# A change to a kernel

A Trainium2 kernel in Tile. Each change is traced through the code before it is run; then its result is given, and at the end why.

## The inputs

From the reference program:

~~~python
D_MODEL = 1024
BATCH = 1
SEQ = 1024
DEPTH = 1
CONV_DIM = D_MODEL
CONV_KERNEL = 31
SSM_EXPAND = 2
SSM_DIM = SSM_EXPAND * D_MODEL
SSM_HEAD_DIM = 64
SSM_HEADS = SSM_DIM // SSM_HEAD_DIM
SSM_GROUPS = 4
SSM_STATE = 128
SSM_CONV = 4
SSM_CHUNK = 128
SSM_BC = 2 * SSM_GROUPS * SSM_STATE
FFN_DIM = 2816
FFN_CONV = 3
DN_ALPHA = (2 * DEPTH) ** 0.25
DN_BETA = (8 * DEPTH) ** -0.25
LN_EPS = 1e-5
RMS_EPS = 1e-5
IN_SIZES = (2 * CONV_DIM, SSM_DIM, SSM_DIM + SSM_BC, SSM_HEADS, D_MODEL, D_MODEL)
IN_DIM = sum(IN_SIZES)
kernel_name = "hybrid_conformer_ssd_deepnorm"
_drawn_inputs = setup_inputs
def setup_inputs(seed: int = 0) -> dict:
    key = jax.random.key(seed)
    ks = jax.random.split(key, 32)
    f32 = jnp.float32
    nrm = lambda k, shape, s: (jax.random.normal(k, shape, f32) * s).astype(f32)
    gain = lambda k, shape: 1.0 + 0.05 * jax.random.normal(k, shape, f32)
    small = lambda k, shape: 0.02 * jax.random.normal(k, shape, f32)
    dt0 = jnp.exp(jax.random.uniform(ks[12], (DEPTH, SSM_HEADS), f32)
                  * (math.log(0.1) - math.log(0.001)) + math.log(0.001))
    return {
        "x": jax.random.normal(ks[0], (BATCH, SEQ, D_MODEL), f32),
        "ln_in_g": gain(ks[1], (D_MODEL,)),
        "ln_in_b": small(ks[2], (D_MODEL,)),
        "w_in": nrm(ks[3], (DEPTH, D_MODEL, IN_DIM), D_MODEL ** -0.5),
        "conv_dw_w": nrm(ks[4], (DEPTH, CONV_KERNEL, CONV_DIM), CONV_KERNEL ** -0.5),
        "conv_dw_b": small(ks[5], (DEPTH, CONV_DIM)),
        "conv_ln_g": gain(ks[6], (DEPTH, CONV_DIM)),
        "conv_ln_b": small(ks[7], (DEPTH, CONV_DIM)),
        "w_conv_out": nrm(ks[8], (DEPTH, CONV_DIM, D_MODEL), DN_BETA * CONV_DIM ** -0.5),
        "ssm_conv_w": nrm(ks[9], (DEPTH, SSM_CONV, SSM_DIM + SSM_BC), SSM_CONV ** -0.5),
        "ssm_conv_b": small(ks[10], (DEPTH, SSM_DIM + SSM_BC)),
        "ssm_dt_bias": dt0 + jnp.log(-jnp.expm1(-dt0)),
        "ssm_a_log": jnp.log(jax.random.uniform(ks[13], (DEPTH, SSM_HEADS), f32, 1.0, 16.0)),
        "ssm_d": gain(ks[14], (DEPTH, SSM_HEADS)),
        "ssm_norm_w": gain(ks[15], (DEPTH, SSM_DIM)),
        "w_ssm_out": nrm(ks[16], (DEPTH, SSM_DIM, D_MODEL), DN_BETA * SSM_DIM ** -0.5),
        "w_o": nrm(ks[17], (DEPTH, D_MODEL, D_MODEL), DN_BETA * D_MODEL ** -0.5),
        "ln1_g": gain(ks[18], (DEPTH, D_MODEL)),
        "ln1_b": small(ks[19], (DEPTH, D_MODEL)),
        "w_ffn_up": nrm(ks[20], (DEPTH, D_MODEL, 2 * FFN_DIM), DN_BETA * D_MODEL ** -0.5),
        "ffn_dw_w": nrm(ks[21], (DEPTH, FFN_CONV, 2 * FFN_DIM), FFN_CONV ** -0.5),
        "ffn_dw_b": small(ks[22], (DEPTH, 2 * FFN_DIM)),
        "w_ffn_down": nrm(ks[23], (DEPTH, FFN_DIM, D_MODEL), DN_BETA * FFN_DIM ** -0.5),
        "ln2_g": gain(ks[24], (DEPTH, D_MODEL)),
        "ln2_b": small(ks[25], (DEPTH, D_MODEL)),
    }
def setup_inputs(seed=0):
    import zlib
    import numpy as np
    out = dict(_drawn_inputs(seed))
    spreads = {}
    factors = {'ln_in_b': 2.68,
     'conv_dw_b': 8.0,
     'conv_ln_g': 8.0,
     'conv_ln_b': 43.425,
     'ssm_conv_b': 8.0,
     'ssm_d': 8.0,
     'ssm_norm_w': 6.706,
     'ln1_b': 2.833,
     'ffn_dw_b': 8.0,
     'ln2_b': 2.812}
    for name, (base, spread) in spreads.items():
        noise = np.random.default_rng([zlib.crc32(name.encode()), seed]).standard_normal(out[name].shape)
        drawn = base * np.exp(spread * noise) if base else spread * noise
        out[name] = __import__('jax').numpy.asarray(drawn.astype(out[name].dtype))
    for name, factor in factors.items():
        out[name] = (out[name] * factor).astype(out[name].dtype)
    return out
~~~

## The kernel

This version passes the check below. Parts that the changes do not touch are left out, as marked.

~~~python
from contextlib import ExitStack
import concourse.bass as bass
import concourse.tile as tile
from concourse import mybir
from concourse.masks import make_identity, make_lower_triangular, make_upper_triangular
from concourse._compat import with_exitstack
F32 = mybir.dt.float32
F32R = mybir.dt.float32r
AF = mybir.ActivationFunctionType
ALU = mybir.AluOpType
AX = mybir.AxisListType
PSUM = bass.MemoryType.PSUM
DRAM = bass.MemoryType.DRAM
P = 128
D = 1024
T = 1024
HALF = 512
KD = D // P
FF = 2816
NF = FF // P
KC = 31
LEAD = 8
HEADS = 32
GROUPS = 4
HP = 64
ALPHA = 2.0 ** 0.25
EPS = 1e-5
PC_DTB = 0
PC_CW = 1
PC_CB = PC_CW + 8 * KC
PC_LG = PC_CB + 8
PC_LB = PC_LG + 8
PC_SW = PC_LB + 8
PC_SB = PC_SW + 24 * 4
PC_FW = PC_SB + 24
PC_FB = PC_FW + 44 * 3
PC_N = PC_FB + 44
RW_ING, RW_INB, RW_1G, RW_1B, RW_2G, RW_2B = (i * D for i in range(6))
RW_AL = 6 * D
RW_N = RW_AL + HEADS
CT_A, CT_G, CT_X, CT_B, CT_C, CT_DT, CT_GA, CT_GB = 0, 8, 16, 32, 36, 40, 41, 49
CT_N = 57
# ... lines 43 to 57 left out
):
    nc = tc.nc
    V, A, G, TE, SY = nc.vector, nc.scalar, nc.gpsimd, nc.tensor, nc.sync
    def pool(name, bufs=1, **kw):
        return tc.tile_pool(name=name, bufs=bufs, reuse_waits="tile", **kw)
    const = ctx.enter_context(tc.tile_pool(name="const", bufs=1))
    big = ctx.enter_context(tc.tile_pool(name="big", bufs=2))
    wst = ctx.enter_context(tc.tile_pool(name="wst", bufs=3))
    wsp = ctx.enter_context(tc.tile_pool(name="wsp", bufs=3))
    dram = ctx.enter_context(tc.tile_pool(name="scr", bufs=1, space=DRAM))
    pacc = ctx.enter_context(tc.tile_pool(name="pacc", bufs=4, space=PSUM))
    psm = ctx.enter_context(tc.tile_pool(name="psm", bufs=4, space=PSUM))
    n_ps = [0]
    def bank(which):
        n_ps[0] += 1
        pl, tag = (pacc, "acc") if which else (psm, "sm")
        return pl.tile([P, 512], F32, tag=tag, name=f"{tag}{n_ps[0]}")
    ident = const.tile([P, P], F32, name="ident")
    make_identity(nc, ident)
    edge = ctx.enter_context(pool("edge", side="right"))
    edge.tile([P, 56], F32, name="edge")
    mean_stack = ExitStack()
    mean_w = mean_stack.enter_context(pool("mean", side="right")).tile([P, P], F32, name="mean_w")
# ... lines 81 to 83 left out
    upper = statep.tile([P, P], F32, name="upper")
    make_upper_triangular(nc, upper, 1.0, diag=True)
    later = statep.tile([P, P], F32, name="later")
    make_lower_triangular(nc, later, 1.0, diag=False)
    ones = statep.tile([P, P], F32, name="ones")
    V.memset(ones, 1.0)
    eps = const.tile([P, 1], F32, name="eps")
    V.memset(eps, EPS)
    pc = const.tile([P, PC_N + 88], F32, name="pc")
    a_log = statep.tile([P, HEADS], F32, name="a_log")
    nskip = statep.tile([P, 2, 16], F32, name="nskip")
    pick = statep.tile([P, 4, 4], F32, name="pick")
# ... lines 96 to 98 left out
    u_halo = statep.tile([P, 24, 3], F32, name="u_halo")
    G.memset(u_halo, 0.0)
    v_halo = statep.tile([P, 8, KC - 1], F32, name="v_halo")
    G.memset(v_halo, 0.0)
    fold = statep.tile([2 * HEADS, HEADS], F32, name="fold")
    V.tensor_add(fold, ident[: 2 * HEADS, :HEADS], ident[: 2 * HEADS, HEADS : 2 * HEADS])
    states = [statep.tile([P, HALF], F32, name=f"state{g}") for g in range(GROUPS)]
    dts = [statep.tile([P, 4, HEADS], F32, name=n) for n in ("dtv", "wds")]
    edc = statep.tile([P, 2, 4, HEADS], F32, name="edc")
    cums = statep.tile([P, 4, HEADS], F32, name="cums")
    h_scr = [dram.tile([HALF, D], F32, name=f"h_scr{i}") for i in range(2)]
    h1_scr = dram.tile([T, D], F32, name="h1_scr")
    first_scr = [dram.tile([2, P, HALF], F32, name=f"first_scr{j}") for j in range(LEAD)]
    NK = NF // 2
    b11_scr = [dram.tile([P, HALF], F32, name=f"b11_scr{k}") for k in range(NK)]
    b2_scr, t32_scr, t41_scr = (
        [dram.tile([P, T], F32, name=f"{n}_scr{k}") for k in range(NK)] for n in ("b2", "t32", "t41")
    )
    c_scr = [dram.tile([8, P, HALF], F32, name=f"c_scr{i}") for i in range(2)]
    g_scr = [dram.tile([8, P, HALF], F32, name=f"g_scr{i}") for i in range(2)]
    e_scr = [dram.tile([HEADS, HALF], F32, name=f"e_scr{i}") for i in range(2)]
    cum_scr = [dram.tile([GROUPS, 4, 8, P], F32, name=f"cum_scr{i}") for i in range(2)]
    r_scr = [dram.tile([GROUPS, HALF], F32, name=f"r_scr{i}") for i in range(2)]
    y_scr = [dram.tile([8, P, HALF], F32, name=f"y_scr{i}") for i in range(2)]
    def weights(src, name, pl=None, eng=None, bufs=None):
        with tc.high_priority(offset=4000):
            st = wst.tile([P, D], F32, tag="st", name=f"st_{name}")
            SY.dma_start(st, src)
            w = (pl or wsp).tile([P, 2, D], F32R, tag="w", bufs=bufs, name=f"w_{name}")
            A.copy(w[:, 0, :], st)
            (eng or V).tensor_tensor(
                out=w[:, 1, :], in0=st, in1=w[:, 0, :].bitcast(F32), op=ALU.subtract
            )
        return w
    def weights_side_by_side(src, name):
        with tc.high_priority(offset=4000):
            st = wst.tile([P, D], F32, tag="st", name=f"st_{name}")
            SY.dma_start(st, src)
            w = wsp.tile([P, 2, D], F32R, tag="w", name=f"w_{name}")
            sv = st.rearrange("p (k c) -> p k c", k=KD)[:, :, :HEADS]
            wv = w[:, 0, : KD * 2 * HEADS].rearrange("p (k c) -> p k c", k=KD)
            hi, lo = wv[:, :, :HEADS], wv[:, :, HEADS:]
            A.copy(hi, sv)
            V.tensor_tensor(out=lo, in0=sv, in1=hi.bitcast(F32), op=ALU.subtract)
        return wv
    def big_tile(name):
        return big.tile([P, 2, KD, HALF], F32R, tag="big", name=name)
    def mm3(ps, wa, xa, start, stop, more=False):
        TE.matmul(ps, wa(0), xa(0), start=start, stop=False, skip_group_check=more)
        TE.matmul(ps, wa(0), xa(1), start=False, stop=False, skip_group_check=more)
        TE.matmul(ps, wa(1), xa(0), start=False, stop=stop, skip_group_check=more)
    def project(ps, w, xs):
        for k in range(KD):
            mm3(
                ps,
                lambda i: w[:, i, k * P : (k + 1) * P],
                lambda i: xs[:, i, k, :],
                k == 0,
                k == KD - 1,
            )
    def split_to(dst, j, src):
        A.copy(dst[:, 0, j, :], src)
        V.tensor_tensor(
            out=dst[:, 1, j, :], in0=src, in1=dst[:, 0, j, :].bitcast(F32), op=ALU.subtract
        )
    def transpose_to(dst, src, t, k0, n):
        for q in range(0, n, 4):
            pt = bank(0)
            for i in range(4):
                TE.transpose(
                    pt[:, i * P : (i + 1) * P], src[:, (q + i) * P : (q + i + 1) * P], ident
                )
            pv = pt.rearrange("p (k t) -> p k t", k=4)
            hi = dst[:, 0, k0 + q : k0 + q + 4, t * P : (t + 1) * P]
            lo = dst[:, 1, k0 + q : k0 + q + 4, t * P : (t + 1) * P]
            A.copy(hi, pv)
            V.tensor_tensor(out=lo, in0=pv, in1=hi.bitcast(F32), op=ALU.subtract)
    def row(pl, start, n, name, tag=None):
        r = pl.tile([P, n], F32, tag=tag or name, name=name)
        SY.dma_start(r, prow[start : start + n].partition_broadcast(P))
        return r
    def ln_part(pl, t, st, q):
        V.bn_stats(out=st[:, q, :], in_=t[:, q * 512 : (q + 1) * 512])
    def ln_stats(pl, tiles, name, sts=None):
        n = len(tiles)
        mv = pl.tile([P, n, 2], F32, tag="ln_mv", bufs=2, name=f"mv_{name}")
        rs = pl.tile([P, n], F32, tag="ln_rs", bufs=2, name=f"rs_{name}")
        for i, t in enumerate(tiles):
            if sts:
                st = sts[i]
            else:
                st = pl.tile([P, 2, 6], F32, tag="ln_st", bufs=2, name=f"st_{name}{i}")
                for q in range(2):
                    ln_part(pl, t, st, q)
            V.bn_aggr(out=mv[:, i, :], in_=st)
        A.activation(out=rs, in_=mv[:, :, 1], func=AF.Sqrt, bias=eps)
        V.reciprocal(out=rs, in_=rs)
        return mv, rs
    def ln_stats_act(pl, t, name):
        work = pl.tile([P, D], F32, tag="ln_work", name=f"work_{name}")
        mv = pl.tile([P, 1, 2], F32, tag="ln_mv", bufs=2, name=f"mv_{name}")
        rs = pl.tile([P, 1], F32, tag="ln_rs", bufs=2, name=f"rs_{name}")
        mean, var = mv[:, 0, 0:1], mv[:, 0, 1:2]
        A.activation(out=work, in_=t, func=AF.Identity, accum_out=var)
        A.mul(mean, var, -1.0 / D)
        A.activation(out=work, in_=t, func=AF.Square, bias=mean, accum_out=var)
        A.activation(out=rs, in_=var, func=AF.Sqrt, bias=eps, scale=1.0 / D)
        V.reciprocal(out=rs, in_=rs)
        return mv, rs
    def ln_apply(t, mv, rs, i, g, b, op=ALU.subtract):
        V.scalar_tensor_tensor(
            out=t, in0=t, scalar=mv[:, i, 0:1], in1=g, op0=op, op1=ALU.mult
        )
        V.scalar_tensor_tensor(
            out=t, in0=t, scalar=rs[:, i : i + 1], in1=b, op0=ALU.mult, op1=ALU.add
        )
    def ln_in(hh):
        hT = big_tile(f"hT{hh}")
        with pool(f"lnin{hh}", side="right") as pl:
            first = hh == 0
            xts, gb = [], []
            with tc.high_priority(offset=6000):
                for t in range(4):
                    xt = pl.tile([P, D], F32, tag="x", bufs=4, name=f"x{hh}_{t}")
                    r0 = hh * HALF + t * P
                    SY.dma_start(xt, x[r0 : r0 + P, :])
                    xts.append(xt)
                    if first and t == 1:
                        gb = [row(pl, RW_ING, D, "in_g"), row(pl, RW_INB, D, "in_b")]
            if not first:
                gb = [row(pl, RW_ING, D, "in_g"), row(pl, RW_INB, D, "in_b")]
            if first:
                SY.dma_start(pc[:, :PC_N], pcol[:, :PC_N])
                SY.dma_start(a_log, prow[RW_AL : RW_AL + HEADS].partition_broadcast(P))
                SY.dma_start(nskip.rearrange("p i k -> p (i k)"), pcol[:, PC_N:])
            for t, xt in enumerate(xts):
                with tc.high_priority(offset=(6000 - 1000 * (t // 2)) if first else 0):
                    if first and t >= 2:
                        mv, rs = ln_stats_act(pl, xt, f"in{hh}_{t}")
                        ln_apply(xt, mv, rs, 0, *gb, op=ALU.add)
                    else:
                        mv, rs = ln_stats(pl, [xt], f"in{hh}_{t}")
                        ln_apply(xt, mv, rs, 0, *gb)
                    SY.dma_start(h_scr[hh][t * P : (t + 1) * P, :], xt)
                    transpose_to(hT, xt, t, 0, KD)
        return hT
    def time_steps(pl, hh, ps):
        n2 = 2 * HEADS
        dtc = pl.tile([n2, HALF], F32, tag="yo", bufs=2, name=f"dtc{hh}")
        A.activation(
            out=dtc, in_=ps[:n2, :], func=AF.Identity, bias=pc[:n2, PC_DTB : PC_DTB + 1]
        )
        pt = bank(0)
        for c in range(4):
            TE.matmul(
                pt[:, c * HEADS : (c + 1) * HEADS],
                dtc[:, c * P : (c + 1) * P],
                fold,
                start=True,
                stop=True,
            )
        n = 4 * HEADS
        dtv, wds = (d.rearrange("p c h -> p (c h)") for d in dts)
        work = pl.tile([P, 8 * P], F32, tag="m", bufs=2, name=f"sp{hh}")
        v, s, s2, q, a = (work[:, i * n : (i + 1) * n] for i in range(5))
        ea = work[:, 5 * n : 6 * n + HEADS]
        e = ea[:, :n]
        V.tensor_scalar_mul(ea[:, n:], a_log, -1.0)
        V.tensor_copy(v, pt[:, :n])
        A.activation(out=e, in_=v, func=AF.Abs)
        A.activation(out=ea, in_=ea, func=AF.Exp, scale=-1.0)
        V.tensor_scalar_add(s, e, 2.0)
        V.reciprocal(out=s, in_=s)
# ... lines 272 to 280 left out
        V.scalar_tensor_tensor(out=q, in0=q, scalar=1.0, in1=s, op0=ALU.add, op1=ALU.mult)
        V.tensor_scalar_max(v, v, 0.0)
        V.scalar_tensor_tensor(out=dtv, in0=q, scalar=2.0, in1=v, op0=ALU.mult, op1=ALU.add)
        V.scalar_tensor_tensor(
            out=a.rearrange("p (c h) -> p c h", c=4),
            in0=dts[0],
            scalar=-1.0,
            in1=ea[:, n:].unsqueeze(1).to_broadcast([P, 4, HEADS]),
            op0=ALU.mult,
            op1=ALU.mult,
        )
        pa = bank(0)
        for c in range(4):
            TE.matmul(
                pa[:HEADS, c * P : (c + 1) * P],
                a[:, c * HEADS : (c + 1) * HEADS],
                upper,
                start=True,
                stop=True,
            )
        eh = pl.tile([HEADS, HALF], F32, tag="yo", bufs=2, name=f"sp_eh{hh}")
        cum = pl.tile([HEADS, HALF], F32, tag="xsd", name=f"sp_cum{hh}")
        A.activation(out=eh, in_=pa[:HEADS], func=AF.Exp)
        V.tensor_copy(cum, pa[:HEADS])
        for g in range(GROUPS):
            G.dma_start(
# ... lines 307 to 309 left out
        G.dma_start(e_scr[hh], eh)
        pc_t = bank(0)
        for c in range(4):
            TE.matmul(
                pc_t[:, c * HEADS : (c + 1) * HEADS],
                cum[:, c * P : (c + 1) * P],
                ident[:HEADS, :HEADS],
                start=True,
                stop=True,
            )
        V.tensor_copy(cums.rearrange("p c h -> p (c h)"), pc_t[:, :n])
        pe = bank(0)
        for i, m in enumerate((later, ones)):
            TE.matmul(pe[:, i * n : (i + 1) * n], m, a, start=True, stop=True)
        ev = edc.rearrange("p i c h -> p (i c h)")
        A.activation(out=ev, in_=pe[:, : 2 * n], func=AF.Exp)
        V.tensor_mul(wds, dtv, edc[:, 0].rearrange("p c h -> p (c h)"))
    def column(hh, hT, ct):
        ps = bank(1)
        project(ps, weights(wcol[ct], f"c{hh}_{ct}"), hT)
        return ps
    def first_columns(hh, hT, cts):
        wd = weights_side_by_side(wcol[cts[0]], f"c{hh}_{cts[0]}")
        ws = [weights(wcol[ct], f"c{hh}_{ct}", eng=None if hh else G) for ct in cts[1:]]
        pss = [bank(1) for _ in cts]
        for q in range(2):
            ts = slice(q * 256, (q + 1) * 256)
            for j in range(2):
                for k in range(KD):
                    TE.matmul(
                        pss[0][: 2 * HEADS, ts],
                        wd[:, k, :],
                        hT[:, j, k, ts],
                        start=j == 0 and k == 0,
                        stop=j == 1 and k == KD - 1,
                    )
            for w, ps in zip(ws, pss[1:]):
                for n, (i, j) in enumerate(((0, 0), (1, 0), (0, 1))):
                    for k in range(KD):
                        TE.matmul(
                            ps[:, ts],
                            w[:, i, k * P : (k + 1) * P],
                            hT[:, j, k, ts],
                            start=n == 0 and k == 0,
                            stop=n == 2 and k == KD - 1,
                        )
        return pss
    def conv4(pl, hh, ps, j):
        u = pl.tile([P, HALF + 3], F32, tag="u", bufs=3, name=f"u{hh}_{j}")
        o = pl.tile([P, HALF], F32, tag="xbc", bufs=12, name=f"xbc{hh}_{j}")
        wc = PC_SW + j * 4
        A.copy(u[:, 3:], ps)
        A.copy(u[:, :3], u_halo[:, j, :])
        A.activation(out=o, in_=ps, func=AF.Identity, scale=pc[:, wc + 3 : wc + 4])
        for k in range(3):
            V.scalar_tensor_tensor(
                out=o,
                in0=u[:, k : k + HALF],
                scalar=pc[:, wc + k : wc + k + 1],
                in1=o,
                op0=ALU.mult,
                op1=ALU.add,
            )
        if hh == 0:
            A.copy(u_halo[:, j, :], u[:, HALF : HALF + 3])
        A.activation(out=o, in_=o, func=AF.Silu, bias=pc[:, PC_SB + j : PC_SB + j + 1])
        return o
    def glu(pl, hh, hT, i):
        pa, pg = bank(1), bank(1)
        wa = weights(wcol[CT_A + i], f"ga{hh}_{i}")
        project(pa, wa, hT)
        wg = weights(wcol[CT_G + i], f"gg{hh}_{i}")
        project(pg, wg, hT)
        v = pl.tile([P, HALF + KC - 1], F32, tag="v", bufs=4, name=f"v{hh}_{i}")
        s = pl.tile([P, HALF], F32, tag="sig", name=f"sig{hh}_{i}")
        A.activation(out=s, in_=pg, func=AF.Sigmoid)
        A.copy(v[:, : KC - 1], v_halo[:, i, :])
        V.tensor_mul(v[:, KC - 1 :], pa, s)
        if hh == 0:
            A.copy(v_halo[:, i, :], v[:, HALF:])
        return v
    def conv31(pl, hh, vs):
        accs = {}
        for i, v in vs:
            wc = PC_CW + i * KC
            c = pl.tile([P, HALF], F32, tag="c", bufs=2, name=f"c{hh}_{i}")
# ... lines 396 to 414 left out
        for i, _ in vs:
            SY.dma_start(c_scr[hh][i], accs[i])
    def z_gate(pl, hh, hT, g):
        zs = []
        for i in range(0, 4, 2):
            pss = [bank(1) for _ in range(2)]
            for k, ps in enumerate(pss):
                project(ps, weights(wz[4 * g + i + k], f"z{hh}_{g}_{i + k}"), hT)
            for k, ps in enumerate(pss):
                z = pl.tile([P, HALF], F32, tag="zs", bufs=5, name=f"zs{hh}_{g}_{i + k}")
                A.activation(out=z, in_=ps, func=AF.Silu)
                zs.append(z)
        return zs
    def ssd_group(pl, hh, g, xT, BT, CT, gate):
        S = states[g]
        h8 = slice(8 * g, 8 * g + 8)
        acc = pl.tile([P, 4, HALF], F32, tag="ys", name=f"ys{hh}_{g}")
        ev = e_scr[hh].rearrange("(g i j) t -> g j i t", j=2, i=4)
        for j in range(2):
            G.dma_start(acc[j * HP : (j + 1) * HP], ev[g, j].partition_broadcast(HP))
        def heads(t):
            return t.rearrange("p (h q) -> p h q", h=8)
        def per_head(t):
            return t.unsqueeze(2).to_broadcast([P, 8, HP])
        def by_tile(t):
            return t.rearrange("p (i t) -> p i t", i=4)
        for c in range(4):
# ... lines 442 to 449 left out
            if not last:
                TE.transpose(pb[:, :P], BT[:, cs], ident)
                bt = pl.tile([P, P], F32, tag="bt", name=f"bt{nm}")
                A.copy(bt, pb[:, :P])
            TE.matmul(pb[:, P : 2 * P], BT[:, cs], CT[:, cs], start=True, stop=True)
            m = pl.tile([P, 8, P], F32, tag="m", bufs=2, name=f"m{nm}")
# ... lines 456 to 466 left out
            cbm = pl.tile([P, P], F32, tag="cbm", name=f"cbm{nm}")
            V.tensor_mul(cbm, pb[:, P : 2 * P], upper)
            xs = pl.tile([P, HALF], F32, tag="xs", name=f"xs{nm}")
# ... lines 470 to 472 left out
            if not last:
                xsd = pl.tile([P, HALF], F32, tag="xsd", name=f"xsd{nm}")
# ... lines 475 to 477 left out
            V.tensor_tensor(out=m, in0=m, in1=cbm.unsqueeze(1).to_broadcast([P, 8, P]), op=ALU.mult)
            if not first:
                po = bank(0)
                for i in range(4):
                    ts = slice(i * P, (i + 1) * P)
                    TE.matmul(po[:, ts], S[:, ts], CT[:, cs], start=True, stop=True)
                V.tensor_tensor(out=acc[:, :, cs], in0=by_tile(po), in1=acc[:, :, cs], op=ALU.mult)
            if not last:
                pn = bank(0)
                TE.matmul(pn, bt, xsd, start=True, stop=True)
                if first:
                    V.tensor_copy(S, pn)
                else:
                    V.tensor_tensor(
                        out=heads(S), in0=heads(S), in1=per_head(edc[:, 1, c, h8]), op=ALU.mult
                    )
                    V.tensor_add(S, S, pn)
            py = bank(0)
            for h in range(8):
                TE.matmul(
# ... lines 498 to 502 left out
                )
            if first:
                A.copy(acc[:, :, cs], by_tile(py))
            else:
                V.tensor_tensor(out=acc[:, :, cs], in0=acc[:, :, cs], in1=by_tile(py), op=ALU.add)
        zs = gate()
        ss = pl.tile([P, HALF], F32, tag="ss", name=f"ss{hh}_{g}")
        for i, y in enumerate(xT):
# ... lines 511 to 518 left out
            else:
                sq = pl.tile([P, HALF], F32, tag="yo", bufs=2, name=f"sq{hh}_{g}_{i}")
                A.activation(out=sq, in_=y, func=AF.Square)
                V.tensor_add(ss, ss, sq)
        def normed(yT):
            pm = bank(0)
            for c in range(4):
                TE.matmul(
# ... lines 527 to 529 left out
            r = pl.tile([4, P], F32, tag="rr", name=f"rr{hh}_{g}")
# ... lines 531 to 534 left out
            G.dma_start(ss, rd.partition_broadcast(P))
            for i, y in enumerate(xT):
                k = 4 * g + i
                V.scalar_tensor_tensor(
                    out=y, in0=y, scalar=nskip[:, 0, k : k + 1], in1=ss,
                    op0=ALU.mult, op1=ALU.mult,
                )
                split_to(yT, (g % 2) * 4 + i, y)
        return normed
    def ssm_out_first(pl, hh, yT):
        for j in range(8):
            w = weights(wssm[j, 0], f"so{hh}_{j}")
            ps = bank(1)
            project(ps, w, yT)
            y = pl.tile([P, HALF], F32, tag="ya", bufs=2, name=f"ya{hh}_{j}")
            A.copy(y, ps)
            SY.dma_start(y_scr[hh][j], y)
    def mixers(hh, hT):
        pre = first_columns(hh, hT, (CT_DT, CT_B, CT_C))
        with pool(f"mixers{hh}") as pl:
            time_steps(pl, hh, pre[0])
            for g in range(GROUPS):
                BT = conv4(pl, hh, column(hh, hT, CT_B + g) if g else pre[1], 16 + g)
                CT = conv4(pl, hh, column(hh, hT, CT_C + g) if g else pre[2], 20 + g)
                xT = [
                    conv4(pl, hh, column(hh, hT, CT_X + 4 * g + i), 4 * g + i) for i in range(4)
                ]
                if g == 3:
                    ssm_out_first(pl, hh, yT)
                if g % 2:
                    yT = big_tile(f"yT{hh}_{g - 1}")
                if g:
                    done(yT)
                vs = [(i, glu(pl, hh, hT, i)) for i in (2 * g, 2 * g + 1)]
                done = ssd_group(pl, hh, g, xT, BT, CT, lambda: z_gate(pl, hh, hT, g))
                with tc.high_priority(offset=-1500):
                    conv31(pl, hh, vs)
            for j in range(8):
                pg = bank(1)
                project(pg, weights(wcol[CT_GA + j], f"gt{hh}_{j}"), hT)
                ga = pl.tile([P, HALF], F32, tag="ya", bufs=2, name=f"gt{hh}_{j}")
                A.activation(out=ga, in_=pg, func=AF.Sigmoid)
                SY.dma_start(g_scr[hh][j], ga)
                if j == 1:
                    done(yT)
        return yT
    def combine(hh, hT, yT):
        with pool(f"comb{hh}") as pl:
            mb, gates = [], {}
            def gate(j):
                pg = bank(1)
                project(pg, weights(wcol[CT_GB + j], f"gb{hh}_{j}"), hT)
                gb = pl.tile([P, HALF], F32, tag="gate", bufs=3, name=f"gb{hh}_{j}")
                A.activation(out=gb, in_=pg, func=AF.Sigmoid)
                gates[j] = gb
            gate(0)
            gate(1)
            for j in range(8):
                if 0 < j < 7:
                    gate(j + 1)
                gb = gates[j]
                ya = pl.tile([P, HALF], F32, tag="yb", bufs=2, name=f"yb{hh}_{j}")
                SY.dma_start(ya, y_scr[hh][j])
                ps = bank(1)
                project(ps, weights(wssm[j, 1], f"sp{hh}_{j}"), yT)
                m = pl.tile([P, HALF], F32, tag=f"mb{j}", name=f"mb{hh}_{j}")
                V.tensor_add(m, ya, ps)
                V.tensor_mul(m, m, gb)
                mb.append(m)
            with tc.high_priority(offset=300):
                cs = []
                for i in range(8):
                    c = pl.tile([P, HALF], F32, tag=f"c{i}", name=f"cc{hh}_{i}")
                    SY.dma_start(c, c_scr[hh][i])
                    cs.append(c)
                def temp(name, bufs=1):
                    return pl.tile([P, HALF], F32, tag=name, bufs=bufs, name=f"{name}_{hh}")
                mean = temp("mean")
                G.tensor_add(mean, cs[0], cs[1])
                for c in cs[2:]:
                    G.tensor_add(mean, mean, c)
                pm = bank(0)
                TE.matmul(pm, mean_w, mean, start=True, stop=True)
                var = temp("var")
                for i, c in enumerate(cs):
                    V.tensor_tensor(out=c, in0=c, in1=pm, op=ALU.subtract)
                    if i == 0:
                        A.activation(out=var, in_=c, func=AF.Square)
                    else:
                        sq = pl.tile([P, HALF], F32, tag="sq", bufs=2, name=f"csq{hh}_{i}")
                        A.activation(out=sq, in_=c, func=AF.Square)
                        G.tensor_add(var, var, sq)
                pv = bank(0)
                TE.matmul(pv, mean_w, var, start=True, stop=True)
                A.activation(out=var, in_=pv, func=AF.Sqrt, bias=eps)
                V.reciprocal(out=var, in_=var)
                sT = pl.tile([P, 2, KD, HALF], F32R, tag="sT", name=f"sT{hh}")
                for i, c in enumerate(cs):
                    V.tensor_mul(c, c, var)
                    A.activation(
# ... lines 635 to 642 left out
            for j in range(8):
                ga = pl.tile([P, HALF], F32, tag="gate", bufs=3, name=f"gl{hh}_{j}")
# ... lines 645 to 651 left out
    def out_proj(pl, rs, hh, mixT):
        g = row(pl, RW_1G, D, "ln1_g")
        b = row(pl, RW_1B, D, "ln1_b")
        for t in range(4):
            SY.dma_start(rs[t], h_scr[hh][t * P : (t + 1) * P, :])
        sts = [pl.tile([P, 2, 6], F32, name=f"st_o{hh}_{t}") for t in range(4)]
        for q in range(2):
            pss = [bank(1) for _ in range(4)]
            for kp in range(4):
                w = weights(wo[q, kp], f"wo{hh}_{q}_{kp}")
                for t in range(4):
                    for k in range(2):
                        mm3(
                            pss[t],
                            lambda i: mixT[:, i, 2 * kp + k, t * P : (t + 1) * P],
                            lambda i: w[:, i, k * HALF : (k + 1) * HALF],
                            kp == 0 and k == 0,
                            kp == 3 and k == 1,
                        )
            for t in range(4):
                r = rs[t][:, q * HALF : (q + 1) * HALF]
                V.scalar_tensor_tensor(
                    out=r, in0=r, scalar=ALPHA, in1=pss[t], op0=ALU.mult, op1=ALU.add
                )
                ln_part(pl, rs[t], sts[t], q)
        for t in range(4):
            mv, rstd = ln_stats(pl, rs[t : t + 1], f"o{hh}_{t}", sts[t : t + 1])
            ln_apply(rs[t], mv, rstd, 0, g, b)
    def out_proj_pairs(pl, rs, mixT, g, b, done):
        for t in range(4):
            SY.dma_start(rs[t], h_scr[1][t * P : (t + 1) * P, :])
        for pair in range(2):
# ... lines 684 to 703 left out
            for t in ts:
                mv, rstd = ln_stats(pl, rs[t : t + 1], f"o1_{t}")
                ln_apply(rs[t], mv, rstd, 0, g, b)
                done(t)
    def product(ps, w, xs, first):
        for k in range(4):
            mm3(
                ps,
                lambda i: w(i)[:, k * P : (k + 1) * P],
                lambda i: xs(i)[:, k, :],
                first and k == 0,
                k == 3,
                not first,
            )
    def split_pair(pl, src, name, n=D, bufs=None, tag="w"):
        w = pl.tile([P, 2, n], F32R, tag=tag, bufs=bufs, name=f"w_{name}")
        A.copy(w[:, 0, :], src)
        V.tensor_tensor(out=w[:, 1, :], in0=src, in1=w[:, 0, :].bitcast(F32), op=ALU.subtract)
        return w
    def ffn_blocks(tp, qp, mixT):
        g, b = row(tp, RW_1G, D, "ln1_g"), row(tp, RW_1B, D, "ln1_b")
        rows = [tp.tile([P, D], F32, tag="row", bufs=3, name=f"r{t}") for t in range(4)]
        for t in range(4):
            SY.dma_start(rows[t], h1_scr[t * P : (t + 1) * P, :])
        def by_channels(r):
            pv = []
            for q in range(2):
                pt = bank(0)
                for i in range(4):
                    c = (4 * q + i) * P
                    TE.transpose(pt[:, i * P : (i + 1) * P], r[:, c : c + P], ident)
                pv.append(pt.rearrange("p (k t) -> p k t", k=4))
            return pv
        def parts(dst, src):
            A.copy(dst(0), src)
            V.tensor_tensor(out=dst(1), in0=src, in1=dst(0).bitcast(F32), op=ALU.subtract)
        b1 = big_tile("h1b1")
        raw = tp.tile([P, KD, HALF], F32, name="h1raw")
# ... lines 742 to 747 left out
        sums = [qp.tile([P, 2, 4, HALF], F32R, name=f"h1s{i}") for i in (1, 2, 3)]
        rest = [tp.tile([P, D], F32, tag="row", bufs=3, name=f"r{4 + t}") for t in range(4)]
        b2, kept = [], []
        def block_sums(t):
# ... lines 752 to 755 left out
            t0, t1, t2 = (
                tp.tile([P, 4, P], F32, tag=f"ts{i}", bufs=n, name=f"ts{i}_{t}")
# ... lines 758 to 785 left out
    def up_first(upp, fp, bl, j):
# ... lines 787 to 789 left out
        else:
            with tc.high_priority(offset=4000):
                st = wst.tile([P, D], F32, tag="st", name=f"st_ue{j}")
                SY.dma_start(st, wup[2 * j])
                w = [upp.tile([P, D], F32R, tag="o", bufs=3, name=f"ue{i}_{j}") for i in range(2)]
# ... lines 795 to 797 left out
        for q, block in enumerate(("b11", "b21")):
            product(ps, lambda i: w[i][:, q * HALF : (q + 1) * HALF], bl[block], q == 0)
            f = fp.tile([P, HALF], F32, tag="first", bufs=2, name=f"first{q}_{j}")
            A.copy(f, ps)
            A.dma_start(first_scr[j][q], f)
    def up_weights(upp, j):
        with tc.high_priority(offset=2000):
            r1 = wst.tile([P, D], F32, tag="st", name=f"ra{j}")
            SY.dma_start(r1, wup[2 * j])
            if j:
                r2 = upp.tile([P, D], F32, tag="raw", bufs=3, name=f"rb{j}")
            else:
                r2 = wst.tile([P, D], F32, tag="st", name=f"rb{j}")
# ... lines 811 to 813 left out
            s3 = upp.tile([P, HALF], F32, tag="s3", name=f"s3_{j}")
# ... lines 815 to 822 left out
    def up_pair(upp, us, bl, j, kept, ws):
        ue, w24, w10, w3 = ws or up_weights(upp, j)
        ug, uv = us[2 * j % 3], us[(2 * j + 1) % 3]
        s = upp.tile([P, HALF], F32, tag="s", bufs=3, name=f"s{j}")
        early, late = slice(2, 2 + HALF), slice(2 + HALF, 2 + T)
        ps, pz = bank(1), bank(0)
        def t2():
            product(ps, lambda i: w24[:, i, :HALF], bl["t2"], False)
            with tc.high_priority(offset=300):
                A.copy(s, ps)
# ... lines 833 to 852 left out
        with tc.high_priority(offset=300):
# ... lines 854 to 859 left out
        V.tensor_tensor(out=uv[:, early], in0=pz, in1=s, op=ALU.subtract)
        os = []
        j = j // 2 + j % 2 * NK
        for jj, u in ((j, ug), (NF + j, uv)):
            o = upp.tile([P, T], F32, tag="o", bufs=3, name=f"fo{jj}")
# ... lines 865 to 879 left out
        A.activation(out=og, in_=og, func=AF.Silu, bias=pc[:, PC_FB + j : PC_FB + j + 1])
# ... lines 881 to 895 left out
        V.tensor_tensor(out=t[:, early], in0=a[:, late], in1=b[:, late], op=ALU.subtract)
        V.tensor_tensor(out=a[:, late], in0=a[:, early], in1=a[:, late], op=ALU.subtract)
        V.tensor_tensor(out=t[:, late], in0=t[:, early], in1=a[:, early], op=ALU.subtract)
        V.tensor_tensor(out=a[:, early], in0=b[:, early], in1=t[:, late], op=ALU.add)
        G.dma_start(t32_scr[j - NK], t)
        G.dma_start(t41_scr[j - NK], a)
    def down(upp, dp):
        LAST, EARLY = 8, 5
        X, Y = [bank(1) for _ in range(4)], [bank(0) for _ in range(4)]
        def flat_big(name):
            return big_tile(name).bitcast(F32).rearrange("p i k t -> p (i k t)")
        kept, rows = flat_big("c3"), flat_big("rows")
        c3 = [kept[:, k * HALF : (k + 1) * HALF] for k in range(NK)]
        c4 = [dp.tile([P, HALF], F32, name=f"c4_{k}") for k in range(NK - 1)]
        c4.append(upp.tile([P, HALF], F32, tag="s3", name="c4_last"))
        rs = [rows[:, t * D : (t + 1) * D] for t in range(8)]
        sts = [dp.tile([P, 2, 6], F32, name=f"st_f{t}") for t in range(8)]
        E, L = slice(0, HALF), slice(HALF, D)
        gb = []
        def load_rows(p, w):
# ... lines 916 to 922 left out
            if p == 2:
                for n, start in (("g", RW_2G), ("b", RW_2B)):
                    r = upp.tile([P, D], F32, tag="o", bufs=3, name=f"ln2_{n}")
                    G.dma_start(r, prow[start : start + D].partition_broadcast(P))
                    gb.append(r)
        def add(dst, x, y):
            V.tensor_tensor(out=dst, in0=x, in1=y, op=ALU.add)
        n_steps, n_raw = 0, 0
        def raw(name):
            nonlocal n_raw
            n_raw += 1
            pl, tag = ((wst, "st"), (upp, "raw"))[n_raw % 2]
            return pl.tile([P, D], F32, tag=tag, bufs=3, name=f"{name}_{n_raw}")
        last = []
        def load(p, k):
# ... lines 938 to 948 left out
            with tc.high_priority(offset=4000):
# ... lines 950 to 979 left out
                if p == 6 and k >= NK - 4:
                    if not last:
                        last.append(big_tile("last").rearrange("p i k t -> p (i k t)"))
                    w = last[0][:, (k - NK + 4) * 2 * D : (k - NK + 5) * 2 * D]
                    w = w.rearrange("p (i n) -> p i n", i=2)
                else:
                    own = n_steps % 2 and n_steps > 2
                    w = (dp if own else wsp).tile(
                        [P, 2, D], F32R, tag="w", bufs=3, name=f"w_dn{p}_{k}"
                    )
                cuts = ((slice(0, D), st),) if w_st is not c3[k] and w_st is not c4[k] else (
                    (E, w_st), (L, st[:, L])
                )
                for cs, src in cuts:
                    A.copy(w[:, 0, cs], src)
                    V.tensor_tensor(
                        out=w[:, 1, cs], in0=src, in1=w[:, 0, cs].bitcast(F32), op=ALU.subtract
                    )
            n_steps += 1
            return w
        def block(ps, w, t, first, k):
            mm3(
                ps,
                lambda i: w[:, i, HALF + t * P : HALF + (t + 1) * P],
                lambda i: w[:, i, :HALF],
                first and k == 0,
                k == NK - 1,
                not first,
            )
        def own(ps, r, cs, op):
            V.scalar_tensor_tensor(out=r[:, cs], in0=r[:, cs], scalar=ALPHA, in1=ps, op0=ALU.mult, op1=op)
        def more(ps, r, cs, op):
            V.tensor_tensor(out=r[:, cs], in0=r[:, cs], in1=ps, op=op)
        def one(t):
            own(X[t], rs[t], E, ALU.add)
        def two(t):
            more(Y[t], rs[t], E, ALU.add)
            ln_part(dp, rs[t], sts[t], 0)
        def six(t):
            own(X[t], rs[t], L, ALU.subtract)
        def seven(t):
            own(Y[t], rs[4 + t], L, ALU.add)
        def five(t):
            more(X[t], rs[4 + t], L, ALU.subtract)
            ln_part(dp, rs[4 + t], sts[4 + t], 1)
        def four(t):
            more(Y[t], rs[t], L, ALU.add)
            ln_part(dp, rs[t], sts[t], 1)
            ln_out(upp, t, rs[t], *gb, sts[t])
        def three(t):
            own(X[t], rs[4 + t], E, ALU.add)
            ln_part(dp, rs[4 + t], sts[4 + t], 0)
            ln_out(upp, 4 + t, rs[4 + t], *gb, sts[4 + t])
        products = (
            (X, True, one),
# ... lines 1035 to 1040 left out
        )
        for p, (banks, first, then) in enumerate(products):
            end = NK - LAST if p == 6 else NK
            for k in range(end):
                w = load(p, k)
                for t in range(4):
                    block(banks[t], w, t, first, k)
                if k == 4 and p in (0, 1, 2, 4):
                    load_rows(p, w)
            ws = {k: load(p, k) for k in range(end, NK)}
            for t in range(4):
                for k in ws:
                    block(banks[t], ws[k], t, first, k)
                then(t)
    def ln_out(dp, t, r, g, b, st):
        with tc.high_priority(offset=200 if t == 7 else 0):
            mv, rstd = ln_stats(dp, [r], f"f{t}", [st])
            halves = [slice(q * HALF, (q + 1) * HALF) for q in range(2)]
            for cs in halves:
                ln_apply(r[:, cs], mv, rstd, 0, g[:, cs], b[:, cs])
                SY.dma_start(out[t * P : (t + 1) * P, cs], r[:, cs])
    hT = ln_in(0)
    yT = mixers(0, hT)
    mixT = combine(0, hT, yT)
    hT = ln_in(1)
    with pool("rows0") as pl:
        rs = [pl.tile([P, D], F32, name=f"r0_{t}") for t in range(4)]
        out_proj(pl, rs, 0, mixT)
        for t in range(4):
            SY.dma_start(h1_scr[t * P : (t + 1) * P, :], rs[t])
    yT = mixers(1, hT)
    state_stack.close()
    mixT = combine(1, hT, yT)
    mean_stack.close()
    ffn_stack = ExitStack()
    qp = ffn_stack.enter_context(pool("ffq", side="right"))
    with pool("trans") as tp:
        bl = ffn_blocks(tp, qp, mixT)
    upp = ctx.enter_context(pool("up"))
    us = [upp.tile([P, T + 32], F32, name=f"u{i}") for i in range(3)]
    for u in us:
        G.memset(u[:, :2], 0.0)
    with pool("firsts", side="right") as fp:
        for j in range(LEAD):
            if j == LEAD - 1:
                ws = up_weights(upp, 0)
            up_first(upp, fp, bl, j)
    kept = []
    with tc.manual_schedule(engines={mybir.EngineType.PE}):
        pairs = [up_pair(upp, us, bl, 0, kept, ws)]
        next(pairs[0])
        next(pairs[0])
        for j in range(1, NF + 1):
            if j < NF:
                pairs.append(up_pair(upp, us, bl, j, kept, None))
                next(pairs[j])
            next(pairs[j - 1], None)
            if j < NF:
                next(pairs[j])
# ... lines 1100 to 1102 left out
_OUT = "out_0_dram"
def _pack(inputs):
    import numpy as np
    a = {k: np.asarray(v) for k, v in inputs.items()}
    def cols(w):
        n = w.shape[1] // P
        return w.reshape(w.shape[0] // P, P, n, P).transpose(2, 1, 0, 3)
    def flat(w):
        return np.ascontiguousarray(w).reshape(*w.shape[:-2], w.shape[-2] * w.shape[-1])
    w_in = a["w_in"][0]
    o = np.cumsum([0, D, D, 2 * D, 2 * D, 512, 512, HEADS, D, D])
    part = [w_in[:, o[i] : o[i + 1]] for i in range(9)]
    ca, cg, cz, cx, cb, cc, cdt, cga, cgb = part
    dt_pad = np.concatenate([cdt, np.zeros((D, P - HEADS), cdt.dtype)], axis=1)
    wcol = np.concatenate([flat(cols(w)) for w in (ca, cg, cx, cb, cc, dt_pad, cga, cgb)])
    def rows(w, n):
        kt = w.shape[0] // P
        return flat(w.reshape(kt // 2, 2, P, n, HALF).transpose(3, 0, 2, 1, 4))
    def chan(v):
        return v.reshape(*v.shape[:-1], v.shape[-1] // P, P)
    def taps(w):
        c = chan(w)
        return c.transpose(2, 1, 0).reshape(P, -1)
    dtb = np.concatenate([a["ssm_dt_bias"][0], np.zeros(P - HEADS, np.float32)])[:, None]
    pcol = np.concatenate(
        [
# ... lines 1129 to 1169 left out
def kernel(**inputs):
# ... lines 1171 to 1174 left out
    args = [
        nc.dram_tensor(k, v.shape, mybir.dt.from_np(v.dtype), kind="ExternalInput").ap()
        for k, v in arrays.items()
    ]
    args.append(nc.dram_tensor(_OUT, (T, D), F32, kind="ExternalOutput").ap())
# ... lines 1180 to 1184 left out
~~~

## The check

Each version is built for the chip and then run in the instruction-level simulator with its race detector on. The run must end, and the outputs must be finite and agree with the reference within bounds. A version can fail by a data race, a semaphore race, a deadlock, NaN or inf, wrong values, a read of memory that it has not written, or a refusal by the build. The simulator fills memory that was never written with NaN and refuses most reads of bytes that still belong to an earlier tile. Tile gives a tile its slot at its first write; tiles of one tag take their slots in the order in which the code first writes them, while other ready work may be reordered; a deadlock over slots is found when the kernel is built.

## Change 1, to the kernel above

~~~diff
--- before.py
+++ after.py
@@ -130,16 +130,24 @@
                 out=w[:, 1, :], in0=st, in1=w[:, 0, :].bitcast(F32), op=ALU.subtract
             )
         return w
-    def weights_side_by_side(src, name):
-        with tc.high_priority(offset=4000):
-            st = wst.tile([P, D], F32, tag="st", name=f"st_{name}")
-            SY.dma_start(st, src)
-            w = wsp.tile([P, 2, D], F32R, tag="w", name=f"w_{name}")
-            sv = st.rearrange("p (k c) -> p k c", k=KD)[:, :, :HEADS]
-            wv = w[:, 0, : KD * 2 * HEADS].rearrange("p (k c) -> p k c", k=KD)
-            hi, lo = wv[:, :, :HEADS], wv[:, :, HEADS:]
-            A.copy(hi, sv)
-            V.tensor_tensor(out=lo, in0=sv, in1=hi.bitcast(F32), op=ALU.subtract)
+    def raw_weights(ct, name):
+        st = wst.tile([P, D], F32, tag="st", name=f"st_{name}")
+        SY.dma_start(st, wcol[ct])
+        return st
+    def split_weights(st, name):
+        w = wsp.tile([P, 2, D], F32R, tag="w", name=f"w_{name}")
+        A.copy(w[:, 0, :], st)
+        V.tensor_tensor(
+            out=w[:, 1, :], in0=st, in1=w[:, 0, :].bitcast(F32), op=ALU.subtract
+        )
+        return w
+    def weights_side_by_side(st, name):
+        w = wsp.tile([P, 2, D], F32R, tag="w", name=f"w_{name}")
+        sv = st.rearrange("p (k c) -> p k c", k=KD)[:, :, :HEADS]
+        wv = w[:, 0, : KD * 2 * HEADS].rearrange("p (k c) -> p k c", k=KD)
+        hi, lo = wv[:, :, :HEADS], wv[:, :, HEADS:]
+        A.copy(hi, sv)
+        V.tensor_tensor(out=lo, in0=sv, in1=hi.bitcast(F32), op=ALU.subtract)
         return wv
     def big_tile(name):
         return big.tile([P, 2, KD, HALF], F32R, tag="big", name=name)
@@ -196,8 +204,8 @@
         return mv, rs
     def ln_stats_act(pl, t, name):
         work = pl.tile([P, D], F32, tag="ln_work", name=f"work_{name}")
-        mv = pl.tile([P, 1, 2], F32, tag="ln_mv", bufs=2, name=f"mv_{name}")
-        rs = pl.tile([P, 1], F32, tag="ln_rs", bufs=2, name=f"rs_{name}")
+        mv = pl.tile([P, 1, 2], F32, tag="ln_mva", bufs=2, name=f"mv_{name}")
+        rs = pl.tile([P, 1], F32, tag="ln_rsa", bufs=2, name=f"rs_{name}")
         mean, var = mv[:, 0, 0:1], mv[:, 0, 1:2]
         A.activation(out=work, in_=t, func=AF.Identity, accum_out=var)
         A.mul(mean, var, -1.0 / D)
@@ -214,25 +222,28 @@
         )
     def ln_in(hh):
         hT = big_tile(f"hT{hh}")
+        cts, ws = (CT_DT, CT_B, CT_C), []
         with pool(f"lnin{hh}", side="right") as pl:
             first = hh == 0
-            xts, gb = [], []
+            xts, gb, raw = [], [], []
             with tc.high_priority(offset=6000):
                 for t in range(4):
                     xt = pl.tile([P, D], F32, tag="x", bufs=4, name=f"x{hh}_{t}")
                     r0 = hh * HALF + t * P
                     SY.dma_start(xt, x[r0 : r0 + P, :])
                     xts.append(xt)
-                    if first and t == 1:
+                    if first and t == 0:
                         gb = [row(pl, RW_ING, D, "in_g"), row(pl, RW_INB, D, "in_b")]
-            if not first:
-                gb = [row(pl, RW_ING, D, "in_g"), row(pl, RW_INB, D, "in_b")]
+                    elif first:
+                        raw.append(raw_weights(cts[t - 1], f"c0_{cts[t - 1]}"))
             if first:
                 SY.dma_start(pc[:, :PC_N], pcol[:, :PC_N])
                 SY.dma_start(a_log, prow[RW_AL : RW_AL + HEADS].partition_broadcast(P))
                 SY.dma_start(nskip.rearrange("p i k -> p (i k)"), pcol[:, PC_N:])
+            else:
+                gb = [row(pl, RW_ING, D, "in_g"), row(pl, RW_INB, D, "in_b")]
             for t, xt in enumerate(xts):
-                with tc.high_priority(offset=(6000 - 1000 * (t // 2)) if first else 0):
+                with tc.high_priority(offset=6000 if first else 0):
                     if first and t >= 2:
                         mv, rs = ln_stats_act(pl, xt, f"in{hh}_{t}")
                         ln_apply(xt, mv, rs, 0, *gb, op=ALU.add)
@@ -241,7 +252,11 @@
                         ln_apply(xt, mv, rs, 0, *gb)
                     SY.dma_start(h_scr[hh][t * P : (t + 1) * P, :], xt)
                     transpose_to(hT, xt, t, 0, KD)
-        return hT
+                    if first and t == 1:
+                        ws.append(weights_side_by_side(raw[0], f"c0_{cts[0]}"))
+                    if first and 1 <= t <= 2:
+                        ws.append(split_weights(raw[t], f"c0_{cts[t]}"))
+        return hT, ws
     def time_steps(pl, hh, ps):
         n2 = 2 * HEADS
         dtc = pl.tile([n2, HALF], F32, tag="yo", bufs=2, name=f"dtc{hh}")
@@ -328,12 +343,11 @@
         ps = bank(1)
         project(ps, weights(wcol[ct], f"c{hh}_{ct}"), hT)
         return ps
-    def first_columns(hh, hT, cts):
-        wd = weights_side_by_side(wcol[cts[0]], f"c{hh}_{cts[0]}")
-        ws = [weights(wcol[ct], f"c{hh}_{ct}", eng=None if hh else G) for ct in cts[1:]]
-        pss = [bank(1) for _ in cts]
-        for q in range(2):
-            ts = slice(q * 256, (q + 1) * 256)
+    def first_columns(hh, hT, wd, *ws):
+        pss = [bank(1) for _ in range(3)]
+        n = HALF if hh else HALF // 2
+        for q in range(HALF // n):
+            ts = slice(q * n, (q + 1) * n)
             for j in range(2):
                 for k in range(KD):
                     TE.matmul(
@@ -344,14 +358,14 @@
                         stop=j == 1 and k == KD - 1,
                     )
             for w, ps in zip(ws, pss[1:]):
-                for n, (i, j) in enumerate(((0, 0), (1, 0), (0, 1))):
+                for m, (i, j) in enumerate(((0, 0), (1, 0), (0, 1))):
                     for k in range(KD):
                         TE.matmul(
                             ps[:, ts],
                             w[:, i, k * P : (k + 1) * P],
                             hT[:, j, k, ts],
-                            start=n == 0 and k == 0,
-                            stop=n == 2 and k == KD - 1,
+                            start=m == 0 and k == 0,
+                            stop=m == 2 and k == KD - 1,
                         )
         return pss
     def conv4(pl, hh, ps, j):
@@ -549,8 +563,12 @@
             y = pl.tile([P, HALF], F32, tag="ya", bufs=2, name=f"ya{hh}_{j}")
             A.copy(y, ps)
             SY.dma_start(y_scr[hh][j], y)
-    def mixers(hh, hT):
-        pre = first_columns(hh, hT, (CT_DT, CT_B, CT_C))
+    def mixers(hh, hT, ws):
+        if hh:
+            with tc.high_priority(offset=4000):
+                ws = [weights_side_by_side(raw_weights(CT_DT, f"c1_{CT_DT}"), f"c1_{CT_DT}")]
+            ws += [weights(wcol[ct], f"c1_{ct}") for ct in (CT_B, CT_C)]
+        pre = first_columns(hh, hT, *ws)
         with pool(f"mixers{hh}") as pl:
             time_steps(pl, hh, pre[0])
             for g in range(GROUPS):
@@ -1059,16 +1077,16 @@
             for cs in halves:
                 ln_apply(r[:, cs], mv, rstd, 0, g[:, cs], b[:, cs])
                 SY.dma_start(out[t * P : (t + 1) * P, cs], r[:, cs])
-    hT = ln_in(0)
-    yT = mixers(0, hT)
+    hT, ws = ln_in(0)
+    yT = mixers(0, hT, ws)
     mixT = combine(0, hT, yT)
-    hT = ln_in(1)
+    hT, ws = ln_in(1)
     with pool("rows0") as pl:
         rs = [pl.tile([P, D], F32, name=f"r0_{t}") for t in range(4)]
         out_proj(pl, rs, 0, mixT)
         for t in range(4):
             SY.dma_start(h1_scr[t * P : (t + 1) * P, :], rs[t])
-    yT = mixers(1, hT)
+    yT = mixers(1, hT, ws)
     state_stack.close()
     mixT = combine(1, hT, yT)
     mean_stack.close()
~~~

### Trace

1. Hunks in the diff's order.
 - The loader `weights_side_by_side` is cut in three. `raw_weights` takes a `wst` "st" tile and a DMA, and `split_weights` takes a `wsp` "w" tile, an ACT copy and a DVE subtract. `weights_side_by_side` now takes an already loaded `st`. The priority block leaves the helpers.
 - `ln_stats_act` uses tags `ln_mva` and `ln_rsa` in place of `ln_mv` and `ln_rs`.
 - `ln_in` loads gains after x0 and raw weights after x1 to x3. The `else` carries the gains for half 1. The priority is a flat 6000 for half 0, the splits are placed at t=1 and t=2, and the return is `hT, ws`.
 - `first_columns` takes ready weights, works with n = 256 or 512, and its inner index is renamed `m`.
 - `mixers` takes `ws` and builds it for hh=1. The top-level calls unpack pairs.

2. Are the raw tiles matched to the right columns? Half 0 runs t=0: x0, then `in_g` and `in_b`. At t=1 comes x1, then `raw_weights(cts[0])`, which is column 40. At t=2 comes x2, then column 32. At t=3 comes x3, then column 36. So `raw` = [DT, B, C].
 In the compute loop, t=0 does neither branch. At t=1 `weights_side_by_side(raw[0], ...)` is appended, and then `split_weights(raw[1], ...)` with `cts[1]`=32. At t=2 `raw[2]` with `cts[2]`=36 follows, and t=3 adds nothing. So `ws` = [wd, wB, wC], which fits `first_columns(hh, hT, wd, *ws)` and the use `pre[0]` for time steps, `pre[1]` for B, `pre[2]` for C.

3. Can the slots of "st" deadlock? `wst` has bufs=3 and nothing precedes these in the printed code, so the three raw tiles take all three slots. Their readers are the ACT copy and DVE subtract at t=1 (two tiles) and t=2 (one). None of these readers needs a fourth "st" tile. The fourth, for column 33 or an X column, comes from `column` in `mixers`; the first is `CT_X` = 16, since at g=0 B and C use `pre`. It waits for the readers of raw[0], which wait only on a completed DMA and on a free "w" slot.
 "w" also has 3 slots: wd, wB, wC fill them. The fourth "w" needs the release of wd, whose last readers are the `first_columns` matmuls. Those need hT and three "acc" banks out of four, none held by anything else. The cycle does not form.

4. Does raised priority put an instruction ahead of its input? The splits at t=1 read `raw[0]` and `raw[1]`, written by SP DMAs traced earlier in the program, so the dependence is recorded and a wait is made. The ACT and DVE queues are in order, but the DMA they wait on sits on the SP queue. Does that queue hold something waiting for ACT or DVE in front? The `h_scr` stores at t=0 wait for `ln_apply`. The loads of the x tiles and raw tiles need no slot wait, and carry the same priority offset as the stores while coming earlier in code. Even if a store of xt0 went ahead of raw1, it waits on x0, the gains and DVE and ACT work, none of which depends on raw1 being later in the queue unless a split were placed before t=0's `ln_apply`. A split not ready would be scheduled only with its input already placed. It closes.

5. The new tags. At half 0, t=0 and 1 use `ln_mv` and `ln_rs` through `ln_stats`, and t=2 and 3 use `ln_mva` and `ln_rsa`, with two slots each. `mv` and `rs` of one t are read by its own `ln_apply`, and no third tile arrives in either tag. `ln_work` keeps one slot: work of t=3 is written after the Square of t=2, both on ACT under a tracked release. The growth is two 8-byte and two 4-byte tiles, padded to about 128 bytes in a pool that exists only in `ln_in(0)`. It is small; the total cannot be formed from the printed lines.

6. Are the gains written before being read? Half 0: `gb` is set at t=0, before the compute loop. Half 1: the `else` sets it, also before the loop. `raw` stays empty in half 1 and `first and ...` guards every index of it, so `ws` returns as []. `pc`, `a_log` and `nskip` keep their DMAs under `if first`.

7. Half 1 weights. `if hh:` replaces the empty list by `[weights_side_by_side(raw_weights(CT_DT, ...), ...)]` under offset 4000, the old priority. `ws += [weights(...)]` gives B and C with `eng` None, so V, as before. The order of "st" and "w" first writes is DT, B, C, then columns. Names `st_c1_40`, `w_c1_40`, `w_c1_32` do not repeat: later B columns are 33 to 35 and C columns 37 to 39.

8. The half-0 subtract moves from GpSimd to DVE. Its operands are all SBUF, start at partition 0, and are fp32 or an fp32 view; the output F32R has the same form as elsewhere. DVE reads `w[:, 0, :]` written by ACT, a cross-engine dependence that Tile tracks. With no GpSimd instruction left there, no wait is lost, since the waits are derived from accesses.

9. Side-by-side layout: `sv` is [128, 8, 32]; `wv` covers 8*64 = 512 columns of `w[:, 0]`. `hi` and `lo` write all 64 columns of each k. `wd[:, k, :]` reads only these, so the unwritten remainder of w is never touched.

10. PSUM in `first_columns`. Half 0: n=256, q=0,1, ts = 0:256 and 256:512. The first matmul of q=1 has start, which clears the written bits of its whole 2 KiB bank (the Trainium skill's PSUM page). Is a group of q=0 still open in that bank? No: for bank 0 q=0 stopped at j=1, k=7, and banks 1 and 2 stopped at m=2, k=7. Data stays, only bits clear.
 Half 1: n=512, a single q, ts=0:512. An output of 512 fp32 is exactly one bank, the limit the Trainium skill gives for a matmul. The moving operand `hT[:, j, k, 0:512]` is [128, 512], as `project` already uses.

11. Does the rename matter? Had the inner loop kept `n`, it would have shadowed the width and broken ts at q=1. With `m`, `n` stays 256; start holds at m=0,k=0 and stop at m=2,k=7. The pairs (0,0),(1,0),(0,1) give hi*hi, lo*hi and hi*lo.

12. Scope. `hT, ws = ln_in(0)` is consumed by `mixers(0, hT, ws)`; `ws` from `ln_in(1)` is [] and `out_proj` does not take it. The later top-level `ws = up_weights(upp, 0)` rebinds after the last `mixers`. `mixers` rebinds only its own parameter. The left-out lines of `time_steps`, `ssd_group` and others are not altered by the diff.

13. Weighing. No fault was found. The riskiest access is the early hold of all three "st" and all three "w" slots during `ln_in(0)`. It is closed by the splits at t=1 and t=2, which free "st", and by `pre = first_columns(hh, hT, *ws)` standing before any `column`, which frees "w". The forecast is that the version passes; the remaining doubt is the scheduler's treatment of equal priority offsets.

Verdict before the run: it passes the check (chance of passing: 92 in 100).

### Result

The version passed the check. It also gave the right result on a Trainium2 chip.

## Why change 1 passed

A near version deadlocked:

~~~text
DeadlockException: Deadlock detected!
Tile w_wo0_0_0_5253 (needed by I-5254, InstTensorCopy from kernel.py::128) is waiting for a slot of tag 'w' of pool 'wsp' (bufs=3); all of that tag's slots are held by w_c1_32_5220, w_c1_36_5225, w_c1_40_5215.
Tile st_wo0_0_3_5338 (needed by I-5339, InstDMACopy from kernel.py::126) is waiting for a slot of tag 'st' of pool 'wst' (bufs=3); all of that tag's slots are held by st_wo0_0_0_5251, st_wo0_0_1_5280, st_wo0_0_2_5309.
If the tiles on a line above must be live at the same time, raise bufs= for their tag or give some of them another tag.
  line 1198, in kernel: with tile.TileContext(nc, schedule_with_timeline_sim=True) as tc:
~~~

From that version to this one:

~~~diff
--- before.py
+++ after.py
@@ -257,8 +257,4 @@
                     if first and 1 <= t <= 2:
                         ws.append(split_weights(raw[t], f"c0_{cts[t]}"))
-        if not first:
-            with tc.high_priority(offset=4000):
-                ws = [weights_side_by_side(raw_weights(cts[0], f"c1_{cts[0]}"), f"c1_{cts[0]}")]
-            ws += [weights(wcol[ct], f"c1_{ct}") for ct in cts[1:]]
         return hT, ws
     def time_steps(pl, hh, ps):
@@ -569,4 +565,8 @@
             SY.dma_start(y_scr[hh][j], y)
     def mixers(hh, hT, ws):
+        if hh:
+            with tc.high_priority(offset=4000):
+                ws = [weights_side_by_side(raw_weights(CT_DT, f"c1_{CT_DT}"), f"c1_{CT_DT}")]
+            ws += [weights(wcol[ct], f"c1_{ct}") for ct in (CT_B, CT_C)]
         pre = first_columns(hh, hT, *ws)
         with pool(f"mixers{hh}") as pl:
~~~

The easiest place to break is half 1. `ln_in(1)` is followed by `out_proj(pl, rs, 0, mixT)` and only then by `mixers(1, hT, ws)`, and tag "w" of `wsp` has three slots. The near version made the three half-1 weights at the end of `ln_in`. They took every "w" slot, and their last readers are the matmuls of `first_columns` inside `mixers(1, ...)`.

`out_proj` then calls `weights(wo[q, kp], ...)`. The message shows `w_wo0_0_0_5253` waiting while `w_c1_32_5220`, `w_c1_36_5225` and `w_c1_40_5215` hold the slots. The readers could not go first: `out_proj` takes four "acc" tiles of `pacc` (bufs=4), and `first_columns` takes its "acc" tiles later in code. That half of the cycle is likely, as the message does not name it. The "st" line follows: three `st_wo0` tiles wait for copies into "w" tiles.

In this version the `if hh:` block stands directly before `pre = first_columns(hh, hT, *ws)`, so `out_proj`'s "w" tiles take their slots first. Half 0 may make its weights early because no other "w" user stands between `ln_in(0)` and `first_columns`. The rule, that tiles of one tag are first written in code order, is a stated rule of Tile; the message confirms the holders.

The trace in hindsight. The forecast was right. Step 3 decided half 0: three "st" and three "w" tiles fill the slots, and `first_columns` frees "w" before any `column`. For half 1, step 7 gives the order DT, B, C, then columns, and step 12 notes that `ws` from `ln_in(1)` is [] and that `out_proj` does not take it. Neither asks what `out_proj` would need if those weights were made earlier, and step 13 names half 0 as the riskiest place, so the line that protects half 1 is never named as such. The pass settles, for this build, the doubt about equal priority offsets in steps 4 and 13. No step rested on left-out lines.

To carry over. When weight preparation is moved ahead of its consumer, list every tile of the same tag first written between the new place and the last reader. If the held tiles fill all slots and that reader needs something the later user takes first, the build deadlocks.
